# A change to a kernel

A Trainium2 kernel in Tile. Each change is traced through the code before it is run; then its result is given, and at the end why.

## The inputs

From the reference program:

~~~python
D_MODEL = 1024
BATCH = 1
SEQ = 512
DEPTH = 1
D_MIX = D_MODEL
HEAD_DIM = 64
SB_HEADS = 8
SB_WIDTH = SB_HEADS * HEAD_DIM
SG_HEADS = 8
SG_WIDTH = SG_HEADS * HEAD_DIM
D_IN = 3 * SB_WIDTH + 2 * SG_WIDTH
CHUNK = 128
Q_BLOCK = 128
N_GROUPS = 4
EXPERTS_PER_GROUP = 8
TOP_K = 2
D_EXPERT = 512
EPS = 1e-6
kernel_name = "hymba_style_stickbreak_sgmlp_hiermoe"
_drawn_inputs = setup_inputs
def setup_inputs(seed: int = 0) -> dict:
    key = jax.random.key(seed)
    ks = jax.random.split(key, 20)
    f32 = jnp.float32
    nrm = lambda k, shape, s: jax.random.normal(k, shape, f32) * s
    gain = lambda k, shape: 1.0 + 0.02 * jax.random.normal(k, shape, f32)
    L, G, E = DEPTH, N_GROUPS, EXPERTS_PER_GROUP
    return {
        "x": jax.random.normal(ks[0], (BATCH, SEQ, D_MODEL), f32),
        "attn_norm_g": gain(ks[1], (L, D_MODEL)),
        "w_in": nrm(ks[2], (L, D_MODEL, D_IN), D_MODEL ** -0.5),
        "sg_norm_g": gain(ks[3], (L, SG_WIDTH)),
        "w_spatial": nrm(ks[4], (L, SG_HEADS, CHUNK, CHUNK), CHUNK ** -0.5),
        "b_spatial": gain(ks[5], (L, SG_HEADS, CHUNK)),
        "sb_out_norm_g": gain(ks[6], (L, SB_WIDTH)),
        "sg_out_norm_g": gain(ks[7], (L, SG_WIDTH)),
        "w_out": nrm(ks[8], (L, D_MIX, D_MODEL), D_MIX ** -0.5),
        "ffn_norm_g": gain(ks[9], (L, D_MODEL)),
        "w_router_group": nrm(ks[10], (L, D_MODEL, G), D_MODEL ** -0.5),
        "b_router_group": nrm(ks[11], (L, G), 0.01),
        "w_router_expert": nrm(ks[12], (L, G, D_MODEL, E), D_MODEL ** -0.5),
        "b_router_expert": nrm(ks[13], (L, G, E), 0.01),
        "w_gate": nrm(ks[14], (L, G, E, D_MODEL, D_EXPERT), D_MODEL ** -0.5),
        "w_up": nrm(ks[15], (L, G, E, D_MODEL, D_EXPERT), D_MODEL ** -0.5),
        "w_down": nrm(ks[16], (L, G, E, D_EXPERT, D_MODEL), D_EXPERT ** -0.5),
        "final_norm_g": gain(ks[17], (D_MODEL,)),
    }
def setup_inputs(seed=0):
    import zlib
    import numpy as np
    out = dict(_drawn_inputs(seed))
    spreads = {}
    factors = {'sg_norm_g': 5.018,
     'b_spatial': 3.899,
     'sb_out_norm_g': 3.166,
     'sg_out_norm_g': 4.167,
     'ffn_norm_g': 3.012,
     'b_router_group': 4.4,
     'b_router_expert': 4.963,
     'final_norm_g': 2.876}
    for name, (base, spread) in spreads.items():
        noise = np.random.default_rng([zlib.crc32(name.encode()), seed]).standard_normal(out[name].shape)
        drawn = base * np.exp(spread * noise) if base else spread * noise
        out[name] = __import__('jax').numpy.asarray(drawn.astype(out[name].dtype))
    for name, factor in factors.items():
        out[name] = (out[name] * factor).astype(out[name].dtype)
    return out
~~~

## The kernel

This version passes the check below.

~~~python
from contextlib import ExitStack
import concourse.bass as bass
import concourse.tile as tile
from concourse import mybir
from concourse.masks import make_identity
from concourse._compat import with_exitstack
F32 = mybir.dt.float32
F32R = mybir.dt.float32r
BF = mybir.dt.bfloat16
I32 = mybir.dt.int32
AF = mybir.ActivationFunctionType
OP = mybir.AluOpType
AX = mybir.AxisListType
ET = mybir.EngineType
PS = bass.MemoryType.PSUM
DR = bass.MemoryType.DRAM
P = 128
T = 512
NCH = 4
D = 1024
KD = 8
NH = 8
E = 32
F = 512
EPS = 1e-6
BIG = 1.0e30
SLOTS = 96
SL0 = 48
SL2 = 64
SL1 = SLOTS - SL0
R0 = SLOTS - SL2
PAD = 4096.0
NRB = 2
NRC = 0
NSB = 8
NYB = 3
CB = 1
EV = (0, 1)
SPL = (0, 0, 1, 1, 2, 3, 4, 5, 5, 6, 7, 8, 9, 9, 9, 9, 9, 9)
POOLP = ((0, 2), (0, 2), (0,))
@with_exitstack
def layer_kernel(ctx, tc, xr, xT, gT, w_inT, w_inR, sgg, wsT, bsp, sbg, sog, w_out, ffp, ffg, wr, br,
                 w_gate, w_up, w_down, fing, out, dbg=None):
    nc = tc.nc
    dma = nc.sync.dma_start
    def bcast(ap2d, cols):
        return bass.AP(tensor=ap2d.tensor, offset=ap2d.offset, ap=[[0, P], [1, cols]])
    per = ctx.enter_context(tc.tile_pool(name="per", bufs=1))
    split = ctx.enter_context(tc.tile_pool(name="split", bufs=NSB))
    splits = [split] * NSB
    ringa = ctx.enter_context(tc.tile_pool(name="ringa", bufs=2))
    dram = ctx.enter_context(tc.tile_pool(name="dram", bufs=1, space=DR))
    h = per.tile([P, NCH, D], F32, name="h")
    xn_d = dram.tile([T, D], F32, name="xn_d")
    def raw_tile(name, pool=None):
        return (pool or ringa).tile([P, 4096], F32, tag="raw", name=name)
    def next_split():
        splits.append(splits.pop(0))
        return splits[-1]
    def more_splits(n, name):
        pool = ctx.enter_context(tc.tile_pool(name=name, bufs=n, side="right"))
        splits[:0] = [pool] * n
    def split_piece(src, name, pool=False):
        hi, lo = (next_split().tile(list(src.shape), F32R, tag="hi", name=f"{i}_{name}") for i in ("hi", "lo"))
        nc.scalar.copy(hi, src)
        if pool:
            nc.gpsimd.tensor_tensor(lo, src, hi.bitcast(F32), op=OP.subtract)
        else:
            nc.vector.tensor_tensor(lo, src, hi.bitcast(F32), op=OP.subtract)
        return hi, lo
    def mm3(ps, l, r, first, last):
        (lh, ll), (rh, rl) = l, r
        nc.tensor.matmul(ps, lh, rh, start=first, stop=False)
        nc.tensor.matmul(ps, lh, rl, start=False, stop=False)
        nc.tensor.matmul(ps, ll, rh, start=False, stop=last)
    fea_s, feb_s, xtp = ExitStack(), ExitStack(), ExitStack()
    fea = fea_s.enter_context(tc.tile_pool(name="fea", bufs=1))
    feb = feb_s.enter_context(tc.tile_pool(name="feb", bufs=1))
    xt = xtp.enter_context(tc.tile_pool(name="xtp", bufs=1, side="right")).tile([P, KD, T], F32, name="xt")
    gTs = per.tile([P, KD], F32, name="gTs")
    wqk = [raw_tile("wqk0").rearrange("p (b k c) -> p b k c", b=4, k=KD), None, None]
    wrow = [None, None]
    def load_wT(t_, i):
        dma(wqk[t_][:, i], w_inT[:, t_ * 4 + i])
    load_wT(0, 0)
    dma(gTs, gT)
    for k in range(KD):
        dma(xt[:, k], xT[:, k])
        if k == 4:
            load_wT(0, 1)
    for c in range(NCH):
        dma(h[:, c], xr[c * P:(c + 1) * P])
    def load_wR(i):
        wrow[i] = raw_tile(f"wr{i}").rearrange("p (k c) -> p k c", k=KD)
        for k in range(0, KD, 2):
            dma(wrow[i][:, k:k + 2], w_inR[:, i, k:k + 2])
    load_wR(0)
    load_wT(0, 2)
    load_wT(0, 3)
    nc.scalar.preload_act_table_set("natural_log_exp_and_others")
    identf = per.tile([P, P], F32, name="identf")
    make_identity(nc, identf)
    jp = feb.tile([P, P], I32, name="jp")
    nc.gpsimd.iota(jp, pattern=[[1, P]], base=0, channel_multiplier=-1)
    mhalf = per.tile([P, NCH], F32, name="mhalf")
    nc.gpsimd.memset(mhalf, -0.5)
    slotf = per.tile([P, P], F32, name="slotf")
    nc.gpsimd.iota(slotf, pattern=[[1, P]], base=0, channel_multiplier=0, allow_small_or_imprecise_dtypes=True)
    second = per.tile([P, 1], F32, name="second")
    sec = feb.tile([P, P], F32, name="sec")
    nc.gpsimd.iota(sec, pattern=[[1, SL2], [0, 2]], base=R0, channel_multiplier=0,
                   allow_small_or_imprecise_dtypes=True)
    nc.vector.scalar_tensor_tensor(sec, sec, 1.0, identf, op0=OP.mult, op1=OP.mult, accum_out=second)
    tlocf = per.tile([P, 1], F32, name="tlocf")
    nc.gpsimd.iota(tlocf, pattern=[[0, 1]], base=0, channel_multiplier=1, allow_small_or_imprecise_dtypes=True)
    nc.vector.tensor_tensor(second, second, tlocf, op=OP.subtract)
    codes = per.tile([P, NCH], F32, name="codes")
    nc.gpsimd.iota(codes, pattern=[[1, NCH]], base=-32, channel_multiplier=0, allow_small_or_imprecise_dtypes=True)
    tokc = per.tile([P, NCH], F32, name="tokc")
    nc.gpsimd.iota(tokc, pattern=[[P, NCH]], base=-int(PAD), channel_multiplier=1, allow_small_or_imprecise_dtypes=True)
    desc = per.tile([P, 32], F32, name="desc")
    nc.gpsimd.iota(desc, pattern=[[-1, 32]], base=32, channel_multiplier=0, allow_small_or_imprecise_dtypes=True)
    def rsqrt(dst, ms, n, add=EPS):
        nc.vector.tensor_scalar(ms, ms, add, None, op0=OP.add)
        nc.gpsimd.tensor_tensor(dst, ms, mhalf[:, :n], op=OP.pow)
    xhi = fea.tile([P, KD, T], F32R, tag="mh", name="xhi")
    xlo = fea.tile([P, KD, T], F32R, tag="ml", name="xlo")
    def split_T(t_, i):
        return split_piece(wqk[t_][:, i], f"w{t_}_{i}")
    wq0 = split_T(0, 0)
    for k in range(KD):
        nc.scalar.activation(xhi[:, k], xt[:, k], AF.Copy, scale=gTs[:, k:k + 1])
        nc.vector.scalar_tensor_tensor(xlo[:, k], xt[:, k], gTs[:, k:k + 1], xhi[:, k].bitcast(F32),
                                       op0=OP.mult, op1=OP.subtract)
    wk0 = split_T(0, 1)
    identb = feb.tile([P, P], BF, name="identb")
    nc.vector.tensor_copy(identb, identf)
    ucum = feb.tile([P, P], F32R, name="ucum")
    nc.vector.tensor_scalar(ucum, jp, 0.0, -1.0, op0=OP.is_le, op1=OP.mult)
    mones = feb.tile([P, P], F32R, name="mones")
    nc.vector.tensor_scalar(mones, jp, 0.0, -1.0, op0=OP.mult, op1=OP.add)
    cmask = feb.tile([P, P], BF, name="cmask")
    nc.vector.tensor_scalar(cmask, jp, 0.0, -BIG, op0=OP.is_le, op1=OP.mult)
    sggs = per.tile([P, NCH], F32, name="sggs")
    sbgs = per.tile([P, NCH], F32, name="sbgs")
    sogs = per.tile([P, NCH], F32, name="sogs")
    for t_, s_ in ((sggs, sgg), (sbgs, sbg), (sogs, sog)):
        dma(t_, s_)
    ms1 = per.tile([P, NCH], F32, name="ms1")
    rs1 = per.tile([P, NCH], F32, name="rs1")
    vgn = feb.tile([P, NCH, 512], F32, name="vgn")
    uT = feb.tile([P, NCH, T], F32, name="uT")
    sbT = feb.tile([P, NCH, T], F32, name="sbT")
    rsB = feb.tile([P, T], F32, name="rsB")
    xtp.close()
    att, attp, zps = ExitStack(), ExitStack(), ExitStack()
    ap_ = att.enter_context(tc.tile_pool(name="ap", bufs=1, side="right"))
    mp = attp.enter_context(tc.tile_pool(name="mp", bufs=2, space=PS))
    zp = zps.enter_context(tc.tile_pool(name="zp", bufs=2, space=PS))
    vr = ap_.tile([P, NCH, 512], F32, name="vr")
    def proj_T(t_, i, w=None, ps=None):
        w, wl = w or split_T(t_, i)
        if ps is None:
            ps = mp.tile([P, T], F32, tag="mm", name=f"pT{t_}_{i}")
        for k in range(KD):
            mm3(ps, (w[:, k], wl[:, k]), (xhi[:, k], xlo[:, k]), k == 0, k == KD - 1)
        return ps
    def proj_R(i, evac):
        pieces = [split_piece(wrow[i][:, 2 * j:2 * j + 2], f"w{i}_{j}") for j in range(4)]
        for c in range(NCH):
            ps = mp.tile([P, 512], F32, tag="mm", name=f"pR{i}_{c}")
            ts_ = slice(c * P, (c + 1) * P)
            for k in range(KD):
                hi, lo = pieces[k // 2]
                mm3(ps, (xhi[:, k, ts_], xlo[:, k, ts_]), (hi[:, k % 2], lo[:, k % 2]), k == 0, k == KD - 1)
            evac(c, ps)
    OFF = {0: 0, 1: 512, 3: 896, 2: 1024}
    ZW = 1280
    st, QK = {}, {}
    def evac_qk(hp, nm, ps, scale):
        t = ap_.tile([P, T], F32, tag=nm, name=f"{nm}{hp}")
        nc.vector.scalar_tensor_tensor(t, ps, scale, rsB, op0=OP.mult, op1=OP.mult)
        hi = ap_.tile([P, T], F32R, tag=nm + "h", name=f"{nm}h{hp}")
        lo = ap_.tile([P, T], F32R, tag=nm + "l", name=f"{nm}l{hp}")
        nc.scalar.copy(hi, t)
        nc.vector.tensor_tensor(lo, t, hi.bitcast(F32), op=OP.subtract)
        QK[hp, nm] = (hi, lo)
    def proj_qk(hp):
        i = 2 * (hp % 2)
        evac_qk(hp, "q", proj_T(hp // 2, i), 0.125)
        evac_qk(hp, "k", proj_T(hp // 2, i + 1), 1.0)
    def proj_qk0():
        zq = zp.tile([P, 3, T], F32, tag="z", name="zq")
        proj_T(0, 0, wq0, zq[:, 0])
        proj_T(0, 1, wk0, zq[:, 1])
        for c in range(NCH):
            if c % 2 == 0:
                nc.scalar.activation(vgn[:, 2:4].rearrange("p a b -> p (a b)"), h[:, c], AF.Square, scale=1.0 / 32.0, accum_out=ms1[:, c:c + 1])
            else:
                nc.vector.scalar_tensor_tensor(vgn[:, 0:2].rearrange("p a b -> p (a b)"), h[:, c], 1.0 / 1024.0,
                                               h[:, c], op0=OP.mult, op1=OP.mult, accum_out=ms1[:, c:c + 1])
        rsqrt(rs1, ms1, NCH)
        for c in range(NCH):
            nc.tensor.transpose(zq[:, 2, c * P:(c + 1) * P], rs1[:, c:c + 1].to_broadcast([P, P]), identf)
        nc.scalar.copy(rsB, zq[:, 2])
        evac_qk(0, "q", zq[:, 0], 0.125)
        evac_qk(0, "k", zq[:, 1], 1.0)
    def att_qk(hd):
        hp, r0 = hd // 2, (hd % 2) * 64
        z = zp.tile([P, 1536], F32, tag="z", name=f"z{hd}")
        (qh, ql), (kh, kl) = QK[hp, "q"], QK[hp, "k"]
        rs_ = slice(r0, r0 + 64)
        for c in range(NCH):
            zc = z[:, OFF[c]:OFF[c] + T - c * P]
            ks = slice(c * P, (c + 1) * P)
            for n, (kk, qq) in enumerate(((kh, qh), (kh, ql), (kl, qh))):
                nc.tensor.matmul(zc, kk[rs_, ks], qq[rs_, c * P:], start=n == 0 and c != 3, stop=False,
                                 skip_group_check=True)
            nc.tensor.matmul(z[:, OFF[c]:OFF[c] + P], identb, cmask, start=False, stop=True, skip_group_check=True)
        t = ap_.tile([P, ZW], F32, tag="t", bufs=2, name=f"t{hd}")
        hi = ap_.tile([P, ZW], F32R, tag="shi", bufs=2, name=f"shi{hd}")
        lo = ap_.tile([P, ZW], F32R, tag="slo", name=f"slo{hd}")
        zz = z[:, :ZW]
        nc.scalar.activation(t, zz, AF.Abs)
        nc.scalar.activation(t, t, AF.Exp, scale=-1.0)
        nc.scalar.activation(t, t, AF.Ln, bias=1.0)
        nc.vector.scalar_tensor_tensor(t, zz, 0.0, t, op0=OP.max, op1=OP.add)
        nc.vector.tensor_copy(hi, t)
        nc.vector.tensor_tensor(lo, t, hi.bitcast(F32), op=OP.subtract)
        st[hd] = (z, t, hi, lo)
    def att_cum(hd):
        z, t, hi, lo = st[hd]
        for c in range(NCH):
            o = OFF[c]
            for cc in range(c, NCH):
                oo, ww = OFF[cc], T - cc * P
                lhs = ucum if cc == c else mones
                dst = z[:, o + (cc - c) * P:o + (cc - c) * P + ww]
                nc.tensor.matmul(dst, lhs, hi[:, oo:oo + ww], start=False, stop=False, skip_group_check=True)
                nc.tensor.matmul(dst, lhs, lo[:, oo:oo + ww], start=False, stop=cc == NCH - 1,
                                 skip_group_check=True)
        nc.scalar.activation(t, z[:, :ZW], AF.Exp)
    def att_av(hp):
        for c in range(NCH):
            o, w = OFF[c], T - c * P
            for r in range(2):
                hd = 2 * hp + r
                z, t = st[hd][:2]
                nc.tensor.matmul(z[r * 64:r * 64 + 64, c * P:512], vr[:, c, hd * 64:(hd + 1) * 64], t[:, o:o + w],
                                 start=c == 0, stop=c == NCH - 1, skip_group_check=True)
        for r in range(2):
            nc.vector.tensor_copy(sbT[r * 64:r * 64 + 64, hp], st[2 * hp + r][0][r * 64:r * 64 + 64, :512])
    sqs, rsb = {}, {}
    def branch_sq(b, src, hp):
        if hp == 0:
            sqs[b] = feb.tile([P, T], F32, name=f"sq{b}")
            nc.scalar.activation(sqs[b], src[:, hp], AF.Square)
        else:
            t = feb.tile([P, T], F32, tag="sqt", bufs=2, name=f"sqt{b}_{hp}")
            nc.scalar.activation(t, src[:, hp], AF.Square)
            nc.gpsimd.tensor_tensor(sqs[b], sqs[b], t, op=OP.add)
    def branch_split(b, src, g, hp):
        nc.scalar.activation(mh[:, b * 4 + hp], src[:, hp], AF.Copy, scale=g[:, hp:hp + 1])
        nc.vector.scalar_tensor_tensor(ml[:, b * 4 + hp], src[:, hp], g[:, hp:hp + 1],
                                       mh[:, b * 4 + hp].bitcast(F32), op0=OP.mult, op1=OP.subtract)
    def branch_scale(b):
        pm = mp.tile([P, T], F32, tag="mm", name=f"pm{b}")
        for c in range(NCH):
            nc.tensor.matmul(pm[:, c:c + 1], sqs[b][:, c * P:(c + 1) * P], meanc, start=True, stop=True,
                             skip_group_check=True)
        msb = per.tile([P, NCH], F32, name=f"msb{b}")
        nc.vector.tensor_copy(msb, pm[:, :NCH])
        rsb[b] = per.tile([P, NCH], F32, name=f"rb{b}")
        rsqrt(rsb[b], msb, NCH)
    meanc = per.tile([P, 1], F32, name="meanc")
    nc.vector.memset(meanc, 1.0 / 512.0)
    wst = feb.tile([P, NH, P], F32, name="wst")
    bB = feb.tile([P, NCH, P], F32, name="bB")
    proj_qk0()
    proj_R(0, lambda c, ps: nc.scalar.activation(vr[:, c], ps, AF.Copy, scale=rs1[:, c:c + 1]))
    for hp in range(NCH):
        att_qk(2 * hp)
        att_qk(2 * hp + 1)
        att_cum(2 * hp)
        att_cum(2 * hp + 1)
        att_av(hp)
        branch_sq(0, sbT, hp)
        if hp < 3:
            if hp == 1:
                wqk[1] = raw_tile("wqk1").rearrange("p (b k c) -> p b k c", b=4, k=KD)
                for i in range(4):
                    load_wT(1, i)
            proj_qk(hp + 1)
    att.close()
    ringb = ctx.enter_context(tc.tile_pool(name="ringb", bufs=NRB, side="right"))
    more_splits(4, "split2")
    keep = ctx.enter_context(tc.tile_pool(name="keep", bufs=1, side="right"))
    load_wR(1)
    wqk[2] = raw_tile("wqk2").rearrange("p (b k c) -> p b k c", b=4, k=KD)
    for i in range(4):
        load_wT(2, i)
    tril = feb.tile([P, P], F32, name="tril")
    nc.gpsimd.tensor_scalar(tril, jp, 0.0, None, op0=OP.is_ge)
    dma(wst, wsT)
    nc.gpsimd.tensor_tensor(wst, wst, tril[:, None, :].to_broadcast([P, NH, P]), op=OP.mult)
    for r in range(2):
        dma(bB[r * 64:(r + 1) * 64], bass.AP(tensor=bsp.tensor, offset=bsp.offset + r * P,
                                             ap=[[0, 64], [2 * P, NCH], [1, P]]))
    W = {}
    nraw = [0]
    def load_w(e, i):
        t_ = raw_tile(f"r{e}_{i}", rings[nraw[0] % len(rings)])
        nraw[0] += 1
        dma(t_, (w_gate, w_up, w_down)[i][e])
        W.setdefault(e, [None] * 3)[i] = t_
    order = [(0, 0), (0, 1)] + [x for e in range(1, E) for x in ((e, 0), (e - 1, 2), (e, 1))] + [(E - 1, 2)]
    nload = [0]
    def load_next(n=1):
        for x in order[nload[0]:nload[0] + n]:
            load_w(*x)
        nload[0] += n
    rings = [ringb] * NRB + [ringa] * 2
    load_next(NRB)
    msv = per.tile([P, NCH], F32, name="msv")
    rsv = per.tile([P, NCH], F32, name="rsv")
    def ev_vg(c, ps):
        nc.scalar.activation(vgn[:, c], ps, AF.Gelu_apprx_tanh, scale=rs1[:, c:c + 1])
        sq_ = feb.tile([P, T], F32, tag="sqt", bufs=2, name=f"sqv{c}")
        nc.scalar.activation(sq_, vgn[:, c], AF.Square, scale=512.0 ** -0.5, accum_out=msv[:, c:c + 1])
        rsqrt(rsv[:, c:c + 1], msv[:, c:c + 1], 1)
        nc.vector.tensor_scalar(vgn[:, c], vgn[:, c], rsv[:, c:c + 1], None, op0=OP.mult)
    proj_R(1, ev_vg)
    for hp in range(NCH):
        nc.vector.tensor_tensor(uT[:, hp], proj_T(2, hp), rsB, op=OP.mult)
        nc.scalar.activation(uT[:, hp], uT[:, hp], AF.Gelu_apprx_tanh)
    nc.scalar.preload_act_table_set("natural_log_exp_and_others")
    wo = [None, None]
    for b in (0, 1):
        wo[b] = raw_tile(f"wo{b}").rearrange("p (k c) -> p k c", k=NCH)
        for n in range(2):
            dma(wo[b][:, :, n * 512:(n + 1) * 512], w_out[b][:, :, n * 512:(n + 1) * 512])
    mh = fea.tile([P, KD, T], F32R, tag="mh", name="mhi")
    ml = fea.tile([P, KD, T], F32R, tag="ml", name="mlo")
    zps.close()
    wp = ExitStack()
    op_ = wp.enter_context(tc.tile_pool(name="op", bufs=3, space=PS))
    tp = wp.enter_context(tc.tile_pool(name="tp", bufs=1, space=PS))
    rp = wp.enter_context(tc.tile_pool(name="rp", bufs=1, space=PS))
    PW = {}
    def split_wo(b, n, i):
        src = wo[b][:, 2 * i:2 * i + 2, n * 512:(n + 1) * 512]
        PW.setdefault((b, n), []).append(split_piece(src, f"o{b}_{n}_{i}"))
    def wo_mm(ps, b, n, c, *ks):
        ts_ = slice(c * P, (c + 1) * P)
        for k in ks:
            hi, lo = PW[b, n][k // 2]
            mm3(ps, (mh[:, b * 4 + k, ts_], ml[:, b * 4 + k, ts_]), (hi[:, k % 2], lo[:, k % 2]), k == 0, k == 3)
    def wo_add(ps, b, n, c):
        cs = slice(n * 512, (n + 1) * 512)
        nc.vector.scalar_tensor_tensor(h[:, c, cs], ps, rsb[b][:, c:c + 1], h[:, c, cs], op0=OP.mult, op1=OP.add)
    def mix(hp):
        mx = mp.tile([P, T], F32, tag="mm", name=f"mx{hp}")
        for c in range(NCH):
            for r in range(2):
                hd = 2 * hp + r
                nc.tensor.matmul(mx[r * 64:(r + 1) * 64, c * P:(c + 1) * P], vgn[:, c, hd * 64:(hd + 1) * 64],
                                 wst[:, hd], start=True, stop=True, skip_group_check=True)
        tmp = feb.tile([P, T], F32, tag="sqt", bufs=2, name=f"tm{hp}")
        nc.vector.scalar_tensor_tensor(tmp.rearrange("p (c t) -> p c t", c=NCH), mx.rearrange("p (c t) -> p c t", c=NCH),
                                       sggs[:, hp:hp + 1], bB[:, hp, None, :].to_broadcast([P, NCH, P]),
                                       op0=OP.mult, op1=OP.add)
        nc.vector.tensor_tensor(uT[:, hp], uT[:, hp], tmp, op=OP.mult)
    XS, PC, GU, HS, YS, SG, SEL = {}, {}, {}, {}, {}, {}, {}
    def split_w(e, i, *pcs):
        for pc in pcs:
            src = W[e][i][:, pc * 1024:(pc + 1) * 1024].rearrange("p (a c) -> p a c", a=2)
            PC[e, i, pc] = split_piece(src, f"e{e}_{i}_{pc}", pc in POOLP[i])
    early_splits = [(split_wo, 0, 1, 1), (split_wo, 1, 0, 0), (split_wo, 1, 0, 1), (split_wo, 1, 1, 0),
                    (split_wo, 1, 1, 1)]
    early_splits += [(split_w, 0, 0, pc) for pc in range(4)]
    def ahead(u):
        for f_ in early_splits[SPL[u]:SPL[u + 1]]:
            f_[0](*f_[1:])
            if f_ in ((split_wo, 0, 1, 1), (split_wo, 1, 1, 1), (split_w, 0, 0, 3)):
                load_next()
    for n, i in ((0, 0), (0, 1), (1, 0)):
        split_wo(0, n, i)
    manual = ExitStack()
    manual.enter_context(tc.manual_schedule())
    branch_scale(0)
    branch_split(0, sbT, sbgs, 0)
    branch_split(0, sbT, sbgs, 1)
    mix(0)
    branch_split(0, sbT, sbgs, 2)
    mix(1)
    branch_split(0, sbT, sbgs, 3)
    for u in range(8):
        n, c = divmod(u, 4)
        ps = op_.tile([P, 512], F32, tag="o", name=f"o0_{n}_{c}")
        wo_mm(ps, 0, n, c, *range(4))
        if u < 2:
            mix(u + 2)
        if u < 4:
            branch_sq(1, uT, u)
            branch_split(1, uT, sogs, u)
        if u == 5:
            branch_scale(1)
        wo_add(ps, 0, n, c)
        ahead(u)
    feb_s.close()
    more_splits(4, "split3")
    early = ctx.enter_context(tc.tile_pool(name="early", bufs=1, side="right"))
    xg = early.tile([SLOTS, D], F32, name="xg")
    nc.gpsimd.memset(xg, 0.0)
    rws = ExitStack()
    rw = rws.enter_context(tc.tile_pool(name="rw", bufs=1))
    wrs = rw.tile([P, KD, 36], F32, name="wrs")
    dma(wrs, wr)
    ffgs = rw.tile([P, KD], F32, name="ffgs")
    dma(ffgs, ffg)
    brB = rw.tile([P, 36], F32, name="brB")
    dma(brB, bcast(br, 36))
    ffB = rw.tile([P, KD, P], F32, name="ffB")
    dma(ffB, bcast(ffp, D))
    for k in range(KD):
        nc.vector.tensor_scalar(wrs[:, k], wrs[:, k], ffgs[:, k:k + 1], None, op0=OP.mult)
    trib = rw.tile([P, P], BF, name="trib")
    nc.gpsimd.tensor_scalar(trib, slotf, tlocf, None, op0=OP.is_gt)
    onesb = rw.tile([P, P], BF, name="onesb")
    nc.gpsimd.memset(onesb, 1.0)
    def labels(pool, name, *runs, n=P, tag="lab", bufs=1):
        t_ = pool.tile([P, n], F32, tag=tag, bufs=bufs, name=name)
        nc.gpsimd.memset(t_, -1.0)
        o = 0
        for v, w, *m in runs:
            m = m[0] if m else 1
            nc.gpsimd.iota(t_[:, o:o + w * m], pattern=[[1, w], [0, m]], base=v, channel_multiplier=0,
                           allow_small_or_imprecise_dtypes=True)
            o += w * m
        return t_
    lab1 = labels(rw, "lab1", (SL2, R0), (SL0, SL2 - SL0), n=SL1)
    lab2 = ("lab2", (SL0, SL2 - SL0, 2), (0, SL0, 2))
    lab3 = ("lab3", (SL2, R0), (SL0, SL2 - SL0), (0, SL0))
    lg = rp.tile([P, NCH, 36], F32, name="lg")
    pos_ps = rp.tile([P, 160], F32, name="pos_ps")
    sps = mp.tile([P, 64], F32, tag="mm", name="sps")
    msh = rw.tile([P, 2, NCH], F32, name="msh")
    rs2 = per.tile([P, NCH], F32, name="rs2")
    L = rw.tile([P, NCH, 36], F32, name="L")
    G4 = L[:, :, :4]
    gm = rw.tile([P, NCH], F32, name="gm")
    m1 = rw.tile([P, NCH], F32, name="m1")
    m2 = rw.tile([P, NCH], F32, name="m2")
    oab = keep.tile([P, 2, NCH, 32], BF, name="oab")
    code = rw.tile([P, 2, NCH, 2, 32], BF, name="code")
    soh = rw.tile([P, 2, NCH, SL0], BF, name="soh")
    pos = keep.tile([P, 2, NCH], F32, name="pos")
    hT, xn = {}, {}
    def rt(name, *shape, dt=F32):
        return rw.tile([P, *shape], dt, name=name)
    def tred(o, i, op):
        nc.vector.tensor_reduce(o, i, axis=AX.X, op=op)
    def square(c, n):
        sq_ = rw.tile([P, 512], BF, tag="sq", bufs=1, name=f"rsq{c}_{n}")
        nc.scalar.activation(sq_, h[:, c, n * 512:(n + 1) * 512], AF.Square,
                             scale=1.0 / 32.0, accum_out=msh[:, n, c:c + 1])
        if n == 0:
            nc.vector.tensor_scalar(msh[:, 0, c:c + 1], msh[:, 0, c:c + 1], EPS, None, op0=OP.add)
        else:
            rsqrt(rs2[:, c:c + 1], msh[:, 1, c:c + 1], 1, msh[:, 0, c:c + 1])
    def with_gain(c, n, eng):
        if n == 0:
            xn[c] = rw.tile([P, KD, P], F32, tag="xn", bufs=2, name=f"xn{c}")
        ps_ = slice(n * 64, (n + 1) * 64)
        eng.tensor_tensor(xn[c][:, :, ps_], h[:, c, n * 512:(n + 1) * 512].rearrange("t (p k) -> t k p", k=KD),
                          ffB[:, :, ps_], op=OP.mult)
    def store_xn(c):
        nc.scalar.activation(xn[c], xn[c], AF.Copy, scale=rs2[:, c:c + 1])
        dma(xn_d[c * P:(c + 1) * P], xn[c])
    def turn(c, n):
        pt = tp.tile([P, 512], F32, tag="pt", name=f"pt{c}_{n}")
        for k in range(4):
            kk = n * 4 + k
            nc.tensor.transpose(pt[:, k * P:(k + 1) * P], h[:, c, kk * P:(kk + 1) * P], identf)
        hT[c, n] = rw.tile([P, 4, P], F32, tag="hT", bufs=2, name=f"hT{c}_{n}")
        nc.scalar.copy(hT[c, n], pt.rearrange("p (k t) -> p k t", k=4))
    def logits(c, n):
        for k in range(4):
            nc.tensor.matmul(lg[:, c], hT[c, n][:, k], wrs[:, n * 4 + k], start=n == 0 and k == 0,
                             stop=n == 1 and k == 3, skip_group_check=True)
    def first_max(name, val, mx, n):
        sc = rw.tile([P, n], F32, tag=f"sc{n}", bufs=2, name=name + "_s")
        m = rw.tile([P, 1], F32, tag="fm", bufs=4, name=name + "_m")
        nc.vector.scalar_tensor_tensor(sc, val, mx, desc[:, :n], op0=OP.is_equal, op1=OP.mult)
        yield
        tred(m, sc, OP.max)
        yield
        return sc, m
    def route(c):
        c1 = slice(c, c + 1)
        nc.vector.scalar_tensor_tensor(L[:, c], lg[:, c], rs2[:, c1], brB, op0=OP.mult, op1=OP.add)
        yield
        tred(gm[:, c1], G4[:, c], OP.max)
        yield
        sc, m = yield from first_max(f"og{c}", G4[:, c], gm[:, c1], 4)
        pen = rw.tile([P, 4], F32, tag="pen", bufs=2, name=f"pen{c}")
        nc.vector.tensor_scalar(pen, sc, m, -BIG, op0=OP.not_equal, op1=OP.mult)
        yield
        em = rw.tile([P, 32], F32, tag="em", bufs=2, name=f"em{c}")
        nc.vector.tensor_tensor(em.rearrange("p (g e) -> p g e", g=4),
                                L[:, c, 4:].rearrange("p (g e) -> p g e", g=4),
                                pen[:, :, None].to_broadcast([P, 4, 8]), op=OP.add)
        yield
        for w, mx in enumerate((m1, m2)):
            tred(mx[:, c1], em, OP.max)
            yield
            sc, m = yield from first_max(f"o{w}{c}", em, mx[:, c1], 32)
            nc.vector.tensor_scalar(oab[:, w, c], sc, m, None, op0=OP.is_equal)
            yield
            if w == 0:
                nc.vector.scalar_tensor_tensor(em, oab[:, 0, c], -3.0 * BIG, em, op0=OP.mult, op1=OP.add)
                yield
        nc.gpsimd.tensor_scalar(code[:, :, c, 0], oab[:, :, c], tlocf, None, op0=OP.mult)
        nc.gpsimd.tensor_scalar(code[:, :, c, 1], oab[:, :, c], float(c - 32), None, op0=OP.mult)
    def go(n, *gens):
        for _ in range(n):
            for g in gens:
                next(g, None)
    def pos_mm(c):
        ms = [(trib if cc == c else onesb, oab[:, w, cc]) for cc in range(c + 1) for w in range(2)]
        for i, (l_, r_) in enumerate(ms):
            nc.tensor.matmul(pos_ps[:, c * 32:(c + 1) * 32], l_, r_, start=i == 0, stop=i == len(ms) - 1,
                             skip_group_check=True)
    def positions(c):
        for w in range(2):
            jk = rw.tile([P, 32], F32, tag="jk", bufs=2, name=f"jk{c}_{w}")
            nc.vector.scalar_tensor_tensor(jk, pos_ps[:, c * 32:(c + 1) * 32], 1.0, oab[:, w, c], op0=OP.mult,
                                           op1=OP.mult, accum_out=pos[:, w, c:c + 1])
        nc.vector.tensor_tensor(soh[:, :, c], slotf[:, None, :SL0].to_broadcast([P, 2, SL0]),
                                pos[:, :, c:c + 1].to_broadcast([P, 2, SL0]), op=OP.is_equal)
    def onehot(oh, lab, n, sh):
        nc.vector.tensor_tensor(oh[:, :, :n], lab[:, None, :n].to_broadcast([P, 8, n]),
                                sh.rearrange("p w c -> p (w c)")[:, :, None].to_broadcast([P, 8, n]), op=OP.is_equal)
    def shifted(base, pool, name):
        sh = pool.tile([P, 2, NCH], F32, tag="ssh", bufs=1, name=f"ssh{name}")
        nc.vector.tensor_scalar(sh, pos, float(-base), None, op0=OP.add)
        return sh
    def rows_mm(ps, oh, cs, n):
        for c in cs:
            for w in range(2):
                nc.tensor.matmul(ps[:n], oh[:, w, c], code[:, w, c].rearrange("p a e -> p (a e)"),
                                 start=w == 0 and c == 0, stop=w == 1 and c == NCH - 1, skip_group_check=True)
    def rows(ps, name, n):
        tl = rw.tile([P, 32], F32, tag="stl", bufs=1, name=f"stl{name}")
        nc.vector.tensor_scalar(tl[:n], ps[:n, :32], PAD, None, op0=OP.add)
        gi = keep.tile([P, 32], I32, name=f"gi{name}")
        nc.vector.scalar_tensor_tensor(gi[:n], ps[:n, 32:], 128.0, tl[:n], op0=OP.mult, op1=OP.add)
        return gi
    R = [route(c) for c in range(NCH)]
    for u in range(9):
        c, n = divmod(u, 2)
        pc, pn = divmod(u - 1, 2)
        if u < 8:
            ps = op_.tile([P, 512], F32, tag="o", name=f"o1_{n}_{c}")
            wo_mm(ps, 1, n, c, 0, 1)
        if 3 <= u < 8:
            go(14 if u == 7 else 8, R[(u - 3) // 2])
        if u > 0:
            square(pc, pn)
            turn(pc, pn)
            with_gain(pc, pn, nc.vector if u == 8 else nc.gpsimd)
        if u in (5, 7):
            pos_mm((u - 5) // 2)
        if u == 5:
            positions(0)
        if u < 8:
            wo_mm(ps, 1, n, c, 2, 3)
            wo_add(ps, 1, n, c)
        if u > 0:
            logits(pc, pn)
        if u in (3, 5, 7):
            store_xn((u - 3) // 2)
        if u == 6:
            rows_mm(sps, soh, (0,), SL0)
        ahead(u + 8)
    go(8, R[2])
    store_xn(3)
    pos_mm(2)
    positions(1)
    positions(2)
    rows_mm(sps, soh, (1, 2), SL0)
    go(16, R[3])
    pos_mm(3)
    for c in range(NCH):
        for w in range(2):
            nc.tensor.matmul(pos_ps[:, 128:160], onesb, oab[:, w, c], start=c == 0 and w == 0,
                             stop=c == NCH - 1 and w == 1, skip_group_check=True)
    positions(3)
    rows_mm(sps, soh, (3,), SL0)
    GI = [rows(sps, "a", SL0)]
    def gather(e, part):
        n, o = ((SL0, SL1), (SL1, 0))[part]
        gi = GI[part]
        nc.gpsimd.indirect_dma_start(out=xg[o:o + n], out_offset=None, in_=xn_d,
                                     in_offset=bass.IndirectOffsetOnAxis(ap=gi[:n, e:e + 1], axis=0),
                                     bounds_check=T - 1, oob_is_err=False)
    counts = {}
    def count(e, en):
        if (e, en) not in counts:
            counts[e, en] = nc.values_load(cnt[:1, e:e + 1], engines=[en], min_val=0, max_val=T)
        return counts[e, en]
    def over(e):
        with tc.If(count(e, ET.Pool) > SL0):
            gather(e, 1)
    gather(0, 0)
    split_w(0, 1, 0, 1)
    cnt = keep.tile([P, 33], I32, name="cnt")
    nc.vector.tensor_copy(cnt[:, :32], pos_ps[:, 128:160])
    gb = tp.tile([P, 64], F32, tag="pt", name="spsb")
    onehot(soh.rearrange("p w c s -> p (w c) s"), lab1, SL1, pos)
    rows_mm(gb, soh, range(NCH), SL1)
    GI.append(rows(gb, "b", SL1))
    over(0)
    gd = rt("gd", NCH, 4)
    nc.vector.tensor_tensor(gd, G4, gm[:, :, None].to_broadcast([P, NCH, 4]), op=OP.subtract)
    ge = rt("ge", NCH, 4)
    nc.scalar.activation(ge, gd, AF.Exp)
    gs = rt("gs", NCH)
    tred(gs, ge, OP.add)
    dd = rt("dd", NCH)
    nc.vector.tensor_tensor(dd, m2, m1, op=OP.subtract)
    rr = rt("rr", NCH)
    nc.scalar.activation(rr, dd, AF.Exp)
    cw = keep.tile([P, 2, NCH], F32, name="cw")
    den = rt("den", NCH)
    nc.vector.scalar_tensor_tensor(den, rr, 1.0, gs, op0=OP.add, op1=OP.mult)
    nc.vector.reciprocal(cw[:, 0], den)
    nc.vector.tensor_tensor(cw[:, 1], cw[:, 0], rr, op=OP.mult)
    cmx = rt("cmx", 1)
    tred(cmx, pos_ps[:, 128:160], OP.max)
    nc.vector.tensor_copy(cnt[:, 32:33], cmx)
    two = keep.tile([P, 32], F32, name="two")
    nc.vector.tensor_scalar(two, pos_ps[:, 128:160], float(SL2), None, op0=OP.is_le)
    rsel = keep.tile([P, 32], F32, name="rsel")
    nc.vector.tensor_scalar(rsel, two, second, tlocf, op0=OP.mult, op1=OP.add)
    wp.close()
    attp.close()
    rws.close()
    fea_s.close()
    mo = ctx.enter_context(tc.tile_pool(name="mo", bufs=1))
    tokf = mo.tile([P, T], mybir.dt.int16, name="tokf")
    nc.gpsimd.iota(tokf, pattern=[[1, T]], base=0, channel_multiplier=0)
    cf = mo.tile([P, 8, 2, 32], F32, name="cf")
    for w in range(2):
        for i, v in enumerate((tokc, cw[:, w])):
            nc.vector.tensor_tensor(cf[:, w * NCH:(w + 1) * NCH, i], oab[:, w],
                                    v[:, :, None].to_broadcast([P, NCH, 32]), op=OP.mult)
    def slot_tables(ps, oh):
        for i in range(8):
            nc.tensor.matmul(ps, oh[:, i], cf[:, i].rearrange("p a e -> p (a e)"), start=i == 0, stop=i == 7)
    psg = ctx.enter_context(tc.tile_pool(name="psg", bufs=2, space=PS))
    psm = ctx.enter_context(tc.tile_pool(name="psm", bufs=6, space=PS))
    def bank(name, *shape):
        return psm.tile([P, *shape], F32, tag="m", name=name)
    def parts(xs, x):
        nc.scalar.copy(xs[:, :, :SLOTS, 0], x)
        nc.vector.tensor_tensor(xs[:, :, :SLOTS, 1], x, xs[:, :, :SLOTS, 0].bitcast(F32), op=OP.subtract)
    xs2 = [mo.tile([P, KD, P, 2], F32R, name=f"xs_{i}") for i in range(2)]
    hs1 = mo.tile([P, 4, P, 2], F32R, name="hs")
    for t_ in (*xs2, hs1):
        nc.vector.tensor_scalar(t_[:, :, SLOTS:].rearrange("p k s a -> p k (s a)"),
                                identf[:, None, :2 * R0].to_broadcast([P, t_.shape[1], 2 * R0]), 0.0, None,
                                op0=OP.mult)
    def prep(e):
        xs = xs2[e % 2]
        for n in range(2):
            px = bank(f"px{e}_{n}", 4, SLOTS)
            for k in range(4):
                kk = 4 * n + k
                nc.tensor.transpose(px[:, k], xg[:, kk * P:(kk + 1) * P], identf[:SLOTS, :SLOTS])
            ks = slice(4 * n, 4 * n + 4)
            parts(xs[:, ks], px)
        XS[e] = xs
        SEL[e] = mo.tile([P, SLOTS], F32, tag="sel", bufs=2, name=f"sel{e}")
        nc.vector.tensor_scalar(SEL[e], slotf[:, :SLOTS], rsel[:, e:e + 1], None, op0=OP.is_equal)
    def product(e, blocks, first, last):
        mm = nc.tensor.matmul
        with tc.If(count(e, ET.PE) > SL2) as cmp:
            for (x, hi, lo, ps), f_, l_ in zip(blocks, first, last):
                mm(ps, x[:, :, 0], hi, start=f_, stop=False, skip_group_check=True)
                mm(ps, x[:, :, 0], lo, start=False, stop=False, skip_group_check=True)
                mm(ps, x[:, :, 1], hi, start=False, stop=l_, skip_group_check=True)
        with cmp.Else():
            for (x, hi, lo, ps), f_, l_ in zip(blocks, first, last):
                xa = x[:, R0:SLOTS].rearrange("p s a -> p (s a)")
                mm(ps, xa, hi, start=f_, stop=False, skip_group_check=True)
                mm(ps, xa, lo, start=False, stop=l_, skip_group_check=True)
    def gate_up(e, i):
        ps = GU[e, i] = psg.tile([P, F], F32, tag="gu", name=f"gu{e}_{i}")
        product(e, [(XS[e][:, k], PC[e, i, k // 2][0][:, k % 2], PC[e, i, k // 2][1][:, k % 2], ps)
                    for k in range(KD)], [k == 0 for k in range(KD)], [k == KD - 1 for k in range(KD)])
    def evac(e, i):
        SG[e, i] = mo.tile([P, 4, P], F32, tag="sg", name=f"sg{e}_{i}")
        (nc.scalar.copy, nc.vector.tensor_copy)[EV[i]](SG[e, i], GU[e, i].rearrange("s (p j) -> s j p", j=4))
    def turned(e, i):
        ft = bank(f"ft{e}_{i}", 4, SLOTS)
        for j in range(4):
            nc.tensor.matmul(ft[:, j], SG[e, i][:, j], SEL[e], start=True, stop=True, skip_group_check=True)
        return ft
    def act_gate(e):
        g = mo.tile([P, 4, SLOTS], F32, tag="g", name=f"g{e}")
        nc.scalar.activation(g, turned(e, 0), AF.Silu)
        SG[e] = g
    def act_up(e):
        t_ = SG[e]
        nc.vector.tensor_tensor(t_, turned(e, 1), SG[e], op=OP.mult)
        parts(hs1, t_)
    def down(e):
        YS[e] = [bank(f"y{e}_{n}", 512) for n in range(2)]
        b = [(j, n) for j in range(4) for n in range(2)]
        product(e, [(hs1[:, j], PC[e, 2, j][0][:, n], PC[e, 2, j][1][:, n], YS[e][n]) for j, n in b],
                [j == 0 for j, _ in b], [j == 3 for j, _ in b])
    def results(e):
        yh = mo.tile([P, D], F32R, tag="yh", bufs=NYB, name=f"yh{e}")
        yl = mo.tile([P, D], F32R, tag="yl", bufs=NYB, name=f"yl{e}")
        for n in range(2):
            cs = slice(n * 512, (n + 1) * 512)
            nc.scalar.activation(yh[:, cs], YS[e][n], AF.Copy, scale=tab[:, 1, e:e + 1])
            nc.vector.scalar_tensor_tensor(yl[:, cs], YS[e][n], tab[:, 1, e:e + 1], yh[:, cs].bitcast(F32),
                                           op0=OP.mult, op1=OP.subtract)
        YS[e] = (yh, yl)
    OHT = {}
    def target(e):
        OHT[e] = mo.tile([P, T], F32R, tag="oh", bufs=2, name=f"oh{e}")
        nc.vector.tensor_scalar(OHT[e], tokf, tab[:, 0, e:e + 1], None, op0=OP.is_equal)
    def add_rows(ps, e, u, first, last):
        (yh, yl), oh = YS[e], OHT[e]
        c, n = divmod(u, 2)
        for i, y in enumerate((yh, yl)):
            nc.tensor.matmul(ps, oh[:, c * P:(c + 1) * P], y[:, n * 512:(n + 1) * 512], start=first and i == 0,
                             stop=last and i == 1)
    def into_h(ps, u):
        c, n = divmod(u, 2)
        cs = slice(n * 512, (n + 1) * 512)
        nc.vector.tensor_tensor(h[:, c, cs], ps, h[:, c, cs], op=OP.add)
    def combine(es, *units):
        for u in units:
            ps = bank(f"cb{es[0]}_{u}", 512)
            for e in es:
                add_rows(ps, e, u, e == es[0], e == es[-1])
            into_h(ps, u)
    tab = keep.tile([P, 2, 32], F32, name="tab")
    def tables():
        tabd = mo.tile([P, 2, 32], F32, name="tabd")
        ohf = mo.tile([P, 8, P], F32, tag="yh", bufs=NYB, name="ohf")
        pst = [bank(f"pst{i}", 2, 32) for i in range(2)]
        for i, lab in enumerate((lab3, lab2)):
            onehot(ohf, labels(mo, *lab, tag="oh", bufs=2), P, pos)
            slot_tables(pst[i].rearrange("p a e -> p (a e)"), ohf)
        nc.vector.tensor_copy(tab, pst[0])
        nc.vector.tensor_tensor(tabd, pst[1], tab, op=OP.subtract)
        nc.vector.tensor_tensor(tabd, tabd, two[:, None, :].to_broadcast([P, 2, 32]), op=OP.mult)
        nc.vector.tensor_tensor(tab, tab, tabd, op=OP.add)
        nc.vector.tensor_scalar(tab[:, 0], tab[:, 0], PAD, None, op0=OP.add)
    def big(e, nm, gi, tf):
        wg, wu, wd = W[e]
        xg2 = split.tile([P, D], F32, tag="hi", name=f"xg2{nm}")
        nc.gpsimd.memset(xg2, 0.0)
        nc.gpsimd.indirect_dma_start(out=xg2, out_offset=None, in_=xn_d,
                                     in_offset=bass.IndirectOffsetOnAxis(ap=gi[:, e:e + 1], axis=0),
                                     bounds_check=T - 1, oob_is_err=False)
        x2 = split.tile([P, KD, P], F32, tag="hi", name=f"x2{nm}")
        for n in range(2):
            px = bank(f"p2{nm}_{n}", 4, P)
            for k in range(4):
                kk = 4 * n + k
                nc.tensor.transpose(px[:, k], xg2[:, kk * P:(kk + 1) * P], identf)
            nc.vector.tensor_copy(x2[:, 4 * n:4 * n + 4], px)
        pg = []
        for i, w in enumerate((wg, wu)):
            wk = w.rearrange("p (k f) -> p k f", k=KD)
            ps = psg.tile([P, F], F32, tag="gu", name=f"g2{nm}_{i}")
            for k in range(KD):
                nc.tensor.matmul(ps, x2[:, k], wk[:, k], start=k == 0, stop=k == KD - 1)
            pg.append(ps)
        g2 = mo.tile([P, 4, P], F32, tag="sg", name=f"gg{nm}")
        nc.scalar.activation(g2, pg[0].rearrange("s (p j) -> s j p", j=4), AF.Silu)
        nc.vector.tensor_tensor(g2, pg[1].rearrange("s (p j) -> s j p", j=4), g2, op=OP.mult)
        ft = bank(f"f2{nm}", 4, P)
        for j in range(4):
            nc.tensor.transpose(ft[:, j], g2[:, j], identf)
        h2 = mo.tile([P, 4, P], F32, tag="g", name=f"h2{nm}")
        nc.vector.tensor_copy(h2, ft)
        wdk = wd.rearrange("p (j c) -> p j c", j=4)
        y2 = split.tile([P, D], F32, tag="hi", name=f"y2{nm}")
        for n in range(2):
            ps = bank(f"yy{nm}_{n}", 512)
            for j in range(4):
                nc.tensor.matmul(ps, h2[:, j], wdk[:, j, n * 512:(n + 1) * 512], start=j == 0, stop=j == 3)
            nc.scalar.activation(y2[:, n * 512:(n + 1) * 512], ps, AF.Copy, scale=tf[:, 1, e:e + 1])
        oh = split.tile([P, T], F32, tag="hi", name=f"o2{nm}")
        nc.vector.tensor_scalar(oh, tokf, tf[:, 0, e:e + 1], None, op0=OP.is_equal)
        for c in range(NCH):
            for n in range(2):
                cs = slice(n * 512, (n + 1) * 512)
                ps = bank(f"c2{nm}_{c}_{n}", 512)
                nc.tensor.matmul(ps, oh[:, c * P:(c + 1) * P], y2[:, cs], start=True, stop=True)
                nc.vector.tensor_tensor(h[:, c, cs], ps, h[:, c, cs], op=OP.add)
    split_w(0, 1, 2)
    prep(0)
    split_w(0, 1, 3)
    load_next()
    gather(1, 0)
    over(1)
    for e in range(E + 1):
        due = ((e - 3, e - 2), range(4)) if e % 2 else ((e - 4, e - 3), range(4, 8))
        es, units = due if e > 2 else ((), ())
        if e > 0:
            evac(e - 1, 1)
            if e < E:
                split_w(e, 0, 2, 3)
                load_next()
        if e < E:
            gate_up(e, 0)
        if e > 0:
            split_w(e - 1, 2, 0, 1)
        if e < E:
            evac(e, 0)
        if e == 0:
            tables()
            gate_up(e, 1)
        if e > 0:
            act_up(e - 1)
            split_w(e - 1, 2, 2, 3)
            load_next()
        if e + 1 < E:
            prep(e + 1)
            if e + 2 < E:
                gather(e + 2, 0)
                over(e + 2)
        if e < E:
            act_gate(e)
        cb = CB if e < E else 3
        combine(es, *units[:cb])
        if e > 0:
            down(e - 1)
        if 0 < e < E:
            split_w(e, 1, 0, 1)
        combine(es, *units[cb:])
        if e > 0 and e % 2 == 0:
            target(e - 2)
            target(e - 1)
        if 0 < e < E:
            split_w(e, 1, 2, 3)
            load_next()
        if e > 0:
            results(e - 1)
        if 0 < e < E:
            gate_up(e, 1)
        if e + 1 < E:
            split_w(e + 1, 0, 0, 1)
    manual.close()
    EN = [ET.PE, ET.Activation, ET.DVE, ET.Pool, ET.SP]
    n_max = nc.values_load(cnt[:1, 32:33], engines=EN, min_val=0, max_val=T)
    with tc.If(n_max > SLOTS):
        tabs = []
        tfs = mo.tile([P, 4, 2, 32], F32, tag="yh", bufs=NYB, name="tfs")
        gis = mo.tile([P, 4, 32], I32, tag="yl", bufs=NYB, name="gis")
        for j in range(4):
            oh2 = split.tile([P, 8, P], F32, tag="hi", name=f"oh2{j}")
            onehot(oh2, slotf, P, shifted(SLOTS + P * j, mo, f"x{j}"))
            ps = bank(f"pt2{j}", 2, 32)
            slot_tables(ps.rearrange("p a e -> p (a e)"), oh2)
            tf, gi = tfs[:, j], gis[:, j]
            nc.vector.tensor_copy(tf, ps)
            nc.vector.tensor_scalar(tf[:, 0], tf[:, 0], PAD, None, op0=OP.add)
            nc.vector.tensor_copy(gi, tf[:, 0])
            tabs.append((gi, tf))
        for e in range(E):
            n_e = nc.values_load(cnt[:1, e:e + 1], engines=EN, min_val=0, max_val=T)
            with tc.If(n_e > SLOTS):
                for i in range(3):
                    load_w(e, i)
                big(e, f"{e}_0", *tabs[0])
                for j in range(1, 4):
                    with tc.If(n_e > SLOTS + j * P):
                        big(e, f"{e}_{j}", *tabs[j])
    finB = split.tile([P, D], F32, tag="hi", name="finB")
    dma(finB, bcast(fing, D))
    last = []
    for u in range(8):
        last.append(bank(f"cl{u}", 512) if u < 6 else psg.tile([P, F], F32, tag="gu", name=f"cl{u}"))
        add_rows(last[u], E - 2, u, True, False)
    for u in range(8):
        add_rows(last[u], E - 1, u, False, True)
        into_h(last[u], u)
    ms3 = per.tile([P, NCH, 2], F32, name="ms3")
    rs3 = per.tile([P, NCH], F32, name="rs3")
    for c in range(NCH):
        o = split.tile([P, D], F32, tag="hi", name=f"o{c}")
        for n in range(2):
            cs = slice(n * 512, (n + 1) * 512)
            nc.scalar.activation(o[:, cs], h[:, c, cs], AF.Square, scale=1.0 / 32.0, accum_out=ms3[:, c, n:n + 1])
        nc.vector.tensor_scalar(ms3[:, c, :1], ms3[:, c, :1], ms3[:, c, 1:], EPS, op0=OP.add, op1=OP.add)
        nc.gpsimd.tensor_tensor(rs3[:, c:c + 1], ms3[:, c, :1], mhalf[:, :1], op=OP.pow)
        nc.vector.scalar_tensor_tensor(o, h[:, c], rs3[:, c:c + 1], finB, op0=OP.mult,
                                                           op1=OP.mult)
        dma(out[c * P:(c + 1) * P], o)
def lay_out(x, attn_norm_g, w_in, sg_norm_g, w_spatial, b_spatial, sb_out_norm_g, sg_out_norm_g, w_out,
            ffn_norm_g, w_router_group, b_router_group, w_router_expert, b_router_expert,
            w_gate, w_up, w_down, final_norm_g):
    import numpy as np
    c = np.ascontiguousarray
    def cols(v, n):
        return c(v.reshape(n, P).T)
    xs = x.reshape(T, D)
    wr = np.concatenate([w_router_group[0]] + [w_router_expert[0, g] for g in range(4)], axis=1)
    br = np.concatenate([b_router_group[0], b_router_expert[0].reshape(-1)])
    return {
        "xr": c(xs),
        "xT": c(xs.T.reshape(KD, P, T).transpose(1, 0, 2)),
        "gT": cols(attn_norm_g[0], KD),
        "w_inT": c(w_in[0].reshape(KD, P, 20, P).transpose(1, 2, 0, 3)[:, [0, 4, 1, 5, 2, 6, 3, 7, 12, 13, 14, 15]]),
        "w_inR": c(w_in[0].reshape(KD, P, 5, 512).transpose(1, 2, 0, 3)[:, [2, 4]]),
        "sgg": cols(sg_norm_g[0], NCH),
        "wsT": c(w_spatial[0].transpose(2, 0, 1)),
        "bsp": c(b_spatial[0]),
        "sbg": cols(sb_out_norm_g[0], NCH),
        "sog": cols(sg_out_norm_g[0], NCH),
        "w_out": c(w_out[0].reshape(2, NCH, P, D).transpose(0, 2, 1, 3)),
        "ffp": c(ffn_norm_g[0].reshape(P, KD).T.reshape(1, D)),
        "ffg": cols(ffn_norm_g[0], KD),
        "wr": c(wr.reshape(KD, P, 36).transpose(1, 0, 2)),
        "br": c(br.reshape(1, 36)),
        "w_gate": c(w_gate.reshape(E, P, KD * F)),
        "w_up": c(w_up.reshape(E, P, KD * F)),
        "w_down": c(w_down.reshape(E, P, 4 * D)),
        "fing": c(final_norm_g.reshape(1, D)),
    }
_OUT = (1, 512, 1024)
def kernel(**inputs):
    import numpy as np
    import concourse.bacc as bacc
    from concourse.bass_utils import run_bass_kernel_spmd
    nc = bacc.Bacc("TRN2", target_bir_lowering=False, num_devices=1)
    arrays = lay_out(**{k: np.asarray(v) for k, v in inputs.items()})
    aps = {k: nc.dram_tensor(k, a.shape, mybir.dt.from_np(a.dtype), kind="ExternalInput").ap()
           for k, a in arrays.items()}
    res = nc.dram_tensor("res", (T, D), F32, kind="ExternalOutput").ap()
    with tile.TileContext(nc) as tc:
        layer_kernel(tc, **aps, out=res)
    r = run_bass_kernel_spmd(nc, [arrays], core_ids=[0])
    return r.results[0]["res"].reshape(_OUT)
~~~

## The check

Each version is built for the chip and then run in the instruction-level simulator with its race detector on. The run must end, and the outputs must be finite and agree with the reference within bounds. A version can fail by a data race, a semaphore race, a deadlock, NaN or inf, wrong values, a read of memory that it has not written, or a refusal by the build. The simulator fills memory that was never written with NaN and refuses most reads of bytes that still belong to an earlier tile. Tile gives a tile its slot at its first write; tiles of one tag take their slots in the order in which the code first writes them, while other ready work may be reordered; a deadlock over slots is found when the kernel is built.

## Change 1, to the kernel above

~~~diff
--- before.py
+++ after.py
@@ -57,9 +57,9 @@
     def next_split():
         splits.append(splits.pop(0))
         return splits[-1]
-    def more_splits(n, name):
+    def more_splits(n, name, at):
         pool = ctx.enter_context(tc.tile_pool(name=name, bufs=n, side="right"))
-        splits[:0] = [pool] * n
+        splits[at:at] = [pool] * n
     def split_piece(src, name, pool=False):
         hi, lo = (next_split().tile(list(src.shape), F32R, tag="hi", name=f"{i}_{name}") for i in ("hi", "lo"))
         nc.scalar.copy(hi, src)
@@ -293,7 +293,7 @@
             proj_qk(hp + 1)
     att.close()
     ringb = ctx.enter_context(tc.tile_pool(name="ringb", bufs=NRB, side="right"))
-    more_splits(4, "split2")
+    more_splits(4, "split2", len(splits))
     keep = ctx.enter_context(tc.tile_pool(name="keep", bufs=1, side="right"))
     load_wR(1)
     wqk[2] = raw_tile("wqk2").rearrange("p (b k c) -> p b k c", b=4, k=KD)
@@ -408,7 +408,7 @@
         wo_add(ps, 0, n, c)
         ahead(u)
     feb_s.close()
-    more_splits(4, "split3")
+    more_splits(4, "split3", 0)
     early = ctx.enter_context(tc.tile_pool(name="early", bufs=1, side="right"))
     xg = early.tile([SLOTS, D], F32, name="xg")
     nc.gpsimd.memset(xg, 0.0)
~~~

### Trace

1. Hunks in order.
   - `more_splits` gains a parameter `at`, and the slice insert becomes `splits[at:at] = [pool] * n`. It touches the Python list that chooses the pool for each hi/lo tile (tag "hi").
   - The split2 call passes `len(splits)`, so four split2 entries go to the back rather than the front.
   - The split3 call passes 0, which inserts at the front as before.
   - No shape, bank, engine operand or pool size is altered.

2. Is every caller updated, and is `at` legal? The two calls printed are `more_splits(4, "split2", len(splits))` and `more_splits(4, "split3", 0)`. The list always holds as many entries as it did, because `next_split` appends what it pops. At split2 `len(splits)` is NSB = 8, so `splits[8:8]` extends to 12; at split3 it becomes 16. Both pools open at the same code positions on the same side, 4 slots each, so SBUF space is unchanged.

3. Are the tiles of equal size wherever they land? `split_piece` makes `list(src.shape)`: [P,8,128] from `split_T`, [P,2,512] from `proj_R`, `split_wo` and `split_w`. Each is 1024 fp32 elements, 4 KiB per partition. A piece moving between split and split2 therefore fits.

4. Mapping by piece (hi and lo, 2 tiles), counted from the split2 call.
   - Pieces 0-3 are `proj_R(1)`, 4-7 are `proj_T(2, 0..3)`, 8-10 are the three early `split_wo`.
   - Old: 0,1 in split2; 2-5 in split over -4..-1; 6 onward reuse n-6.
   - New: 0-3 in split over -4..-1; 4,5 in fresh split2; 6 reuses 0, 7 reuses 1, and so on, n-6.
   So only pieces 0-3 meet older holders sooner.

5. Can pieces 0-3 deadlock on those holders? Pieces -4..-1 are the weights of `proj_qk(2)` and `proj_qk(3)`: T(1,0), T(1,1), T(1,2), T(1,3). Their readers are the `mm3` calls in `proj_T`, ending with `evac_qk(3, "k", ...)`, all written before `att.close()`. Those products need `wqk[1]`, loaded at hp == 1, and `mp` banks of earlier projections; nothing there needs a piece of `proj_R(1)`. The waits point backwards only, and prefetch overlap is what is lost.

6. Might a `proj_T(2)` piece, now in fresh split2 slots, be written before pieces 0-3 and block them? Pieces 4,5 sit in a different pool, so they take no split slot. Their PSUM tiles share tag "mm" with pR1, and first writes follow code order, so pR1 goes first. The next split2 users are pieces 10,11, waiting on 4,5, which `proj_T(2,0)` and `proj_T(2,1)` release. No cycle closes. In raw, wr1 follows wqk0, and wqk2 follows wqk1, whose readers are the earlier splits.

7. In the manual region order is fixed, so each reuse needs checking. `ahead` with SPL gives pieces 11 (u=1), 12 (u=3), 13 (u=4), 14 (u=5), 15 (u=6). They need 5, 6, 7, 8, 9. Pieces 5-7 are consumed by `proj_T(2)` before the region; 8 and 9 are `wo` (0,0,0) and (0,0,1), last read by `wo_mm` at u=3. All precede the rewrite.

8. Does split3 at index 0 land badly with the new phase? By then 16 pieces, 32 tiles, have been drawn; 32 mod 12 = 8, so the list is split2*4, split*8. After insertion: split3*4, split2*4, split*8. Pieces 16,17 use split3; 18,19 reuse 10,11 in split2; 20-23 reuse 12-15 in split. Oldest-first still holds, with reuse at n-8 throughout. Pieces 18 and 19 are written at `ahead(10)` and `ahead(11)`, and 10 and 11 were last read at u=7 of the first loop. Pieces 20-23 follow the second loop, where 12-15 are read.

9. Expert loop, middle trip. Order is g2 g3 d0 d1 d2 d3 u0 u1 u2 u3 g0' g1'. Eight back: g2 needs d2 of e-2 (`down(e-2)` ran last trip); d0 needs u0 of e-1 (`gate_up(e-1,1)` ended last trip); u0 needs g0 of e, read by `gate_up(e, 0)` this trip; u2 needs g2, likewise; g0' needs d0, read by `down(e-1)`. The last trip writes only d pieces. Every reader precedes its overwriter.

10. Direct users of `split`: `finB`, the `o{c}` tiles, the `oh2{j}` tiles and `big` come after `manual.close()`. By then `down(31)` has read the last pieces, so eight slots free up as before.

11. Weighing: the riskiest new access is the `proj_R(1)` hi/lo writes over `proj_qk(2)`/`proj_qk(3)` weights, closed by the readers in `proj_T` standing earlier with Tile's slot release. Arithmetic is untouched. The forecast is a pass, with somewhat less prefetch.

Verdict before the run: it passes the check (chance of passing: 95 in 100).

### Result

The version passed the check.

## Why change 1 passed

A near version deadlocked:

~~~text
DeadlockException: Deadlock detected!
Tile hi_e0_0_2_1713 (needed by I-1715, InstTensorCopy from kernel.py::65) is waiting for a slot of tag 'hi' of pool 'split' (bufs=8); all of that tag's slots are held by hi_o1_0_0_1498, hi_o1_0_1_1516, hi_o1_1_0_1544, hi_o1_1_1_1562, lo_o1_0_0_1499, lo_o1_0_1_1517, lo_o1_1_0_1545, lo_o1_1_1_1563.
If the tiles on a line above must be live at the same time, raise bufs= for their tag or give some of them another tag.
  line 950, in kernel: with tile.TileContext(nc) as tc:
~~~

From that version to this one:

~~~diff
--- before.py
+++ after.py
@@ -58,7 +58,7 @@
         splits.append(splits.pop(0))
         return splits[-1]
-    def more_splits(n, name):
+    def more_splits(n, name, at):
         pool = ctx.enter_context(tc.tile_pool(name=name, bufs=n, side="right"))
-        splits.extend([pool] * n)
+        splits[at:at] = [pool] * n
     def split_piece(src, name, pool=False):
         hi, lo = (next_split().tile(list(src.shape), F32R, tag="hi", name=f"{i}_{name}") for i in ("hi", "lo"))
@@ -294,5 +294,5 @@
     att.close()
     ringb = ctx.enter_context(tc.tile_pool(name="ringb", bufs=NRB, side="right"))
-    more_splits(4, "split2")
+    more_splits(4, "split2", len(splits))
     keep = ctx.enter_context(tc.tile_pool(name="keep", bufs=1, side="right"))
     load_wR(1)
@@ -409,5 +409,5 @@
         ahead(u)
     feb_s.close()
-    more_splits(4, "split3")
+    more_splits(4, "split3", 0)
     early = ctx.enter_context(tc.tile_pool(name="early", bufs=1, side="right"))
     xg = early.tile([SLOTS, D], F32, name="xg")
~~~

The dangerous place is the second expansion. When split3 opens, 32 tiles (16 pieces) have been drawn from a 12-entry list, so it reads four `split2`, then eight `split`. `split2` holds pieces 10 and 11 (o0_1_0, o0_1_1), and `split` holds pieces 12-15 (the four o1 pieces).

`more_splits(4, "split3", 0)` puts the fresh slots first. e0_0_0 and e0_0_1 take `split3`. e0_0_2 and e0_0_3 take `split2`, whose holders were last read in the first loop's `n == 1` trips, u=4 to 7. The o1 slots are reused only by `split_w(0, 1, ...)`, written after the second loop.

The near version's `splits.extend([pool] * n)` put `split3` last. e0_0_0 and e0_0_1 took `split2`, so e0_0_2 reached `split`. The message names that tile and the eight o1 hi/lo holders. Its write is at `ahead(10)`, second loop u=2, inside `manual_schedule()`, while `wo_mm(ps, 1, ...)` still reads o1_0_0 at u=4 and 6.

The rule is in the message: a tile waits until a slot of its tag and pool is free. The code's written order supplies the cycle. For split2, `extend` and `len(splits)` insert identically, so the split3 position makes the difference.

On a chip. No chip run of this version is shown, and a pass in the simulator leaves that open.

The trace in hindsight. The forecast was right. Step 8 decided it: 32 mod 12 = 8, `split3` taken first, pieces 18 and 19 over 10 and 11, and 12-15 left alone until the second loop ends. Steps 7 and 9 close the other manual-order reuses, at distances six and eight. Step 11 named the `proj_R(1)` writes as the riskiest access, while the near run shows the split3 position to be the place that breaks. The pass settles the slot questions of steps 5, 6 and 10, since a deadlock over slots is found when the kernel is built. The smaller prefetch overlap of steps 5 and 11 was not run as a timing.

To carry over. When slots are added to a rotating pool list partway through a manually ordered kernel, recount which pool each next tile draws and check that the slot's old holder has its last read earlier in the written order. Fresh slots at the front lengthened the reuse distance at once here, while at the back they left it at six pieces, which deadlocked.
